# Decoder trunk with feed-forward, retention, forgetting attention and gated projections

A Trainium2 kernel in Tile, and a series of changes to it. Each change is traced through the code, then its result is given.

The kernel keeps eight residual blocks in SBUF and runs four feed-forward layers, a retention layer, a forgetting-attention layer and two gated per-layer projections over them. Most fp32 matmul operands are split into a `hi` and a `lo` float32r part, and their products are sums of matmuls of those parts accumulated in PSUM. PE is scheduled manually, in code order, while Tile schedules the other engines and inserts the waits. `Weights` emits loads and splits three sources ahead of use into `wraw` and `wsplit`, and the last six sources go into `wkept`. All PSUM results draw from eight slots of the tag `bank`, and most temporaries from seven slots of the tag `tmp`.

## The inputs

The reference program's inputs, by name, type and shape:

~~~text
x: float32 [1, 512, 1024]
p: float32 [2, 1, 512, 256]
norm_w: float32 [2, 4, 1024]
ffn_w_in: float32 [2, 2, 1024, 5632]
ffn_w_out: float32 [2, 2, 2816, 1024]
ret_w_in: float32 [1, 1024, 6144]
ret_gn_w: float32 [1, 4, 512]
ret_w_out: float32 [1, 2048, 1024]
fox_w_in: float32 [1, 1024, 3088]
fox_b_f: float32 [1, 16]
fox_w_out: float32 [1, 1024, 1024]
ple_w_proj: float32 [2, 256, 1024]
ple_w_gate: float32 [2, 1024, 1024]
final_norm_w: float32 [1024]
~~~

## The kernel

This version passes the check below.

~~~python
import math
from contextlib import ExitStack
import numpy as np
import concourse.bass as bass
import concourse.tile as tile
from concourse import mybir
from concourse._compat import with_exitstack
from concourse.masks import make_identity
F32 = mybir.dt.float32
F32R = mybir.dt.float32r
AF = mybir.ActivationFunctionType
ALU = mybir.AluOpType
AX = mybir.AxisListType
P = 128
S = 512
D = 1024
KB = D // P
NT = S // P
DFF = 2816
NF = DFF // P
EPS = 1e-6
RH = 4
FH = 16
LOOKAHEAD = 3
KEPT = 6
class Weights:
    def __init__(self, nc, raw_pool, split_pool):
        self.nc, self.raw_pool, self.split_pool = nc, raw_pool, split_pool
        self.plan, self.ready, self.used = [], [], 0
        self.low = nc.vector
        self.limit = None
    def emit(self, upto):
        nc = self.nc
        while len(self.ready) < min(upto, self.limit):
            src = self.plan[len(self.ready)]
            n = src.shape[1]
            raw = self.raw_pool.tile([P, 1024], F32, name="wraw")
            hi = self.split_pool.tile([P, 1024], F32R, name="whi")
            lo = self.split_pool.tile([P, 1024], F32R, name="wlo")
            nc.sync.dma_start(out=raw[:, :n], in_=src)
            nc.scalar.copy(hi[:, :n], raw[:, :n])
            self.low.tensor_tensor(
                out=lo[:, :n], in0=raw[:, :n], in1=hi[:, :n].bitcast(F32), op=ALU.subtract
            )
            self.ready.append((hi, lo))
    def emit_parts(self, count, width):
        nc = self.nc
        tiles = [
            (
                self.raw_pool.tile([P, 1024], F32, name="wraw"),
                self.split_pool.tile([P, 1024], F32R, name="whi"),
                self.split_pool.tile([P, 1024], F32R, name="wlo"),
            )
            for _ in range(count)
        ]
        for c in range(0, 1024, width):
            cs = slice(c, c + width)
            for src, (raw, hi, lo) in zip(self.plan, tiles):
                nc.sync.dma_start(out=raw[:, cs], in_=src[:, cs])
                nc.vector.tensor_copy(hi[:, cs], raw[:, cs])
                nc.vector.tensor_tensor(
                    out=lo[:, cs], in0=raw[:, cs], in1=hi[:, cs].bitcast(F32), op=ALU.subtract
                )
            yield
        self.ready += [(hi, lo) for _, hi, lo in tiles]
    def take(self, src):
        assert self.plan[self.used] is src
        self.emit(self.used + 1 + LOOKAHEAD)
        self.used += 1
        return self.ready[self.used - 1]
@with_exitstack
def trunk(ctx, tc, a):
    nc = tc.nc
    ctx.enter_context(tc.manual_schedule(engines={mybir.EngineType.PE}))
    const = ctx.enter_context(tc.tile_pool(name="const", bufs=1))
    hpool = ctx.enter_context(tc.tile_pool(name="hpool", bufs=1))
    hnpool = ctx.enter_context(tc.tile_pool(name="hnpool", bufs=KB))
    wraw = ctx.enter_context(tc.tile_pool(name="wraw", bufs=3))
    wsplit = ctx.enter_context(tc.tile_pool(name="wsplit", bufs=LOOKAHEAD + 1))
    tmp = ctx.enter_context(tc.tile_pool(name="tmp", bufs=7))
    stat = ctx.enter_context(tc.tile_pool(name="stat", bufs=1))
    psum = ctx.enter_context(tc.tile_pool(name="psum", bufs=8, space=bass.MemoryType.PSUM))
    dram = ctx.enter_context(tc.tile_pool(name="dram", bufs=1, space=bass.MemoryType.DRAM))
    W = Weights(nc, wraw, wsplit)
    ffn_src = []
    for i in range(4):
        ins = [(a["ffn_w_in"][i, m], a["ffn_w_in"][i, NF + m]) for m in range(NF)]
        outs = [
            [a["ffn_w_out"][i, m][:, k0 * P : k1 * P] for k0, k1 in ((0, 8), (8, 16), (16, 22))]
            for m in range(KB)
        ]
        ffn_src.append((ins, outs))
    ret_qk = [[a["ret_qk"][c] for c in (2 * h, 2 * h + 1, 8 + 2 * h, 9 + 2 * h)] for h in range(RH)]
    ret_v = [[a["ret_v"][h][:, c * 1024 : (c + 1) * 1024] for c in range(4)] for h in range(RH)]
    ret_g = [[a["ret_g"][4 * h + c] for c in range(4)] for h in range(RH)]
    ret_o = [[a["ret_o"][h, c] for c in range(4)] for h in range(RH)]
    fox_qk = [[a["fox_qk"][8 + p], a["fox_qk"][p]] for p in range(8)]
    fox_v = [[a["fox_v"][h][:, c * 1024 : (c + 1) * 1024] for c in range(4)] for h in range(2)]
    fox_o = [[a["fox_o"][h, c] for c in range(4)] for h in range(2)]
    ple_g = [[a["ple_gate"][l, m] for m in range(KB)] for l in range(2)]
    ple_p = [[a["ple_proj"][l, c] for c in range(2)] for l in range(2)]
    def plan_ffn(i):
        for g, u in ffn_src[i][0]:
            W.plan += [g, u]
        for cs in ffn_src[i][1]:
            W.plan += cs
    def plan_ple(l):
        for m in range(KB):
            if m % 4 == 0:
                W.plan.append(ple_p[l][m // 4])
            W.plan.append(ple_g[l][m])
    plan_ffn(0)
    for h in range(RH):
        W.plan += ret_qk[h] + ret_v[h]
        if 0 < h < RH - 1:
            W.plan += ret_o[h - 1]
        W.plan += ret_g[h]
    W.plan += ret_o[RH - 2] + ret_o[RH - 1]
    plan_ffn(1)
    plan_ple(0)
    plan_ffn(2)
    W.plan.append(a["fox_f"])
    W.plan += fox_v[0]
    for p in range(8):
        W.plan += fox_qk[p]
        if p == 5:
            W.plan += fox_v[1]
    W.plan += fox_o[0] + fox_o[1]
    plan_ffn(3)
    plan_ple(1)
    W.limit = len(W.plan) - KEPT
    h = [hpool.tile([P, S], F32, name=f"h{b}") for b in range(KB)]
    small = const.tile([P, 89], F32, name="small")
    nc.scalar.dma_start(out=small, in_=a["small"])
    nw = lambda n: small[:, n * 8 : n * 8 + 8]
    fw = small[:, 64:72]
    gnw = small[:, 72:88]
    bf = small[0:FH, 88:89]
    xv = a["xT"].rearrange("(b p) t -> b p t", p=P)
    for b in range(KB):
        nc.scalar.dma_start(out=h[b], in_=xv[b])
    ones = const.tile([P, P], F32, name="ones")
    nc.vector.memset(ones, 1.0)
    ones_r = const.tile([P, P], F32R, name="ones_r")
    nc.vector.memset(ones_r.bitcast(F32), 1.0)
    ident = const.tile([P, P], F32, name="ident")
    make_identity(nc, ident)
    def bank():
        return psum.tile([P, S], F32, name="bank")
    def temp(dtype=F32):
        return tmp.tile([P, S], dtype, name="tmp")
    def split(src, hi, lo, scale=None):
        if scale is None:
            nc.scalar.copy(hi, src)
            nc.vector.tensor_tensor(out=lo, in0=src, in1=hi.bitcast(F32), op=ALU.subtract)
        else:
            nc.scalar.activation(hi, src, AF.Identity, scale=scale)
            nc.vector.scalar_tensor_tensor(
                out=lo, in0=src, scalar=scale, in1=hi.bitcast(F32), op0=ALU.mult, op1=ALU.subtract
            )
    def mm3(out, wh, wl, xh, xl, first, last):
        nc.tensor.matmul(out, wh, xh, start=first, stop=False)
        nc.tensor.matmul(out, wh, xl, start=False, stop=False)
        nc.tensor.matmul(out, wl, xh, start=False, stop=last)
    def over_features(acc):
        hi, lo = temp(F32R), temp(F32R)
        split(acc, hi, lo)
        total = bank()
        nc.tensor.matmul(total, ones_r, hi, start=True, stop=False)
        nc.tensor.matmul(total, ones_r, lo, start=False, stop=True)
        return total
    class Norm:
        def __init__(self, gain):
            self.gain, self.hi, self.lo, self.acc = gain, [], [], None
        def halves(self, b):
            hi = hnpool.tile([P, S], F32R, name="hnhi")
            lo = hnpool.tile([P, S], F32R, name="hnlo")
            split(h[b], hi, lo, self.gain[:, b : b + 1])
            self.hi.append(hi)
            self.lo.append(lo)
        def square(self, b, ts_=slice(0, S)):
            if self.acc is None:
                self.acc = stat.tile([P, S], F32, name="acc")
            if b == 0:
                nc.scalar.activation(self.acc[:, ts_], h[b][:, ts_], AF.Square)
            else:
                sq = temp()[:, ts_]
                nc.scalar.activation(sq, h[b][:, ts_], AF.Square)
                nc.gpsimd.tensor_tensor(out=self.acc[:, ts_], in0=self.acc[:, ts_], in1=sq, op=ALU.add)
        def block(self, b):
            self.halves(b)
            self.square(b)
        def rows(self):
            self.r = stat.tile([P, S], F32, name="rows")
            rsqrt(self.r, over_features(self.acc), 1.0 / D)
            return self.r
        def columns(self):
            total = bank()
            for j in range(NT):
                nc.tensor.matmul(
                    total[:, 2 * j : 2 * j + 2], self.acc[:, j * P : (j + 1) * P], ones[:, 0:2],
                    start=True, stop=True,
                )
            self.c = stat.tile([P, NT], F32, name="cols")
            rsqrt(self.c, total[:, 0 : 2 * NT : 2], 1.0 / D, cols=True)
            return self.c
    def rsqrt(out, src, scale, cols=False):
        if cols:
            n = out.shape[1]
            v, t = (stat.tile([P, n], F32, name=x)[:, :] for x in ("cv", "ct"))
        else:
            v, t = temp(), temp()
        nc.vector.tensor_scalar(out=v, in0=src, scalar1=scale, scalar2=EPS, op0=ALU.mult, op1=ALU.add)
        nc.scalar.activation(t, v, AF.Sqrt)
        nc.vector.reciprocal(out, t)
        nc.vector.tensor_tensor(out=t, in0=out, in1=out, op=ALU.mult)
        nc.vector.tensor_tensor(out=t, in0=t, in1=v, op=ALU.mult)
        nc.vector.tensor_scalar(out=t, in0=t, scalar1=-0.5, scalar2=1.5, op0=ALU.mult, op1=ALU.add)
        nc.vector.tensor_tensor(out=out, in0=out, in1=t, op=ALU.mult)
    def proj(src, n):
        wh, wl = W.take(src)
        o = bank()
        for k in range(KB):
            ks = slice(k * P, (k + 1) * P)
            mm3(o, wh[:, ks], wl[:, ks], n.hi[k], n.lo[k], k == 0, k == KB - 1)
        return o
    def ffn(i, n, nxt):
        ins, outs = ffn_src[i]
        with tc.tile_pool(name=f"ffn{i}", bufs=NF, reuse_waits="tile") as pool:
            ahi, alo = [], []
            def finish(g, u):
                sg = temp()
                nc.vector.tensor_tensor(out=sg, in0=g, in1=n.r, op=ALU.mult)
                nc.scalar.activation(sg, sg, AF.Silu)
                nc.vector.tensor_tensor(out=sg, in0=u, in1=sg, op=ALU.mult)
                hi = pool.tile([P, S], F32R, name="ahi")
                lo = pool.tile([P, S], F32R, name="alo")
                split(sg, hi, lo)
                ahi.append(hi)
                alo.append(lo)
            held = None
            for m, (gs, us) in enumerate(ins):
                if i == 0 and m == 0:
                    (gh, gl), (uh, ul) = W.take(gs), W.take(us)
                    g, u = bank(), bank()
                    for k in range(KB):
                        ks = slice(k * P, (k + 1) * P)
                        mm3(g, gh[:, ks], gl[:, ks], n.hi[k], n.lo[k], k == 0, k == KB - 1)
                        mm3(u, uh[:, ks], ul[:, ks], n.hi[k], n.lo[k], k == 0, k == KB - 1)
                else:
                    g = proj(gs, n)
                    u = proj(us, n)
                if m == 0:
                    n.rows()
                else:
                    finish(*held)
                held = (g, u)
            finish(*held)
            for m, cs in enumerate(outs):
                o = bank()
                k = 0
                for c in cs:
                    wh, wl = W.take(c)
                    for j in range(c.shape[1] // P):
                        js = slice(j * P, (j + 1) * P)
                        mm3(o, wh[:, js], wl[:, js], ahi[k], alo[k], k == 0, k == NF - 1)
                        k += 1
                t1 = temp()
                nc.vector.scalar_tensor_tensor(
                    out=t1, in0=o, scalar=0.5, in1=n.r, op0=ALU.mult, op1=ALU.mult
                )
                nc.vector.tensor_tensor(out=h[m], in0=h[m], in1=t1, op=ALU.add)
                nxt.block(m)
    def out_part(srcs, yhi, ylo, nxt, chunks=range(4)):
        for c in chunks:
            wh, wl = W.take(srcs[c])
            for j in range(2):
                m = 2 * c + j
                o = bank()
                for k in range(4):
                    ks = slice((4 * j + k) * P, (4 * j + k + 1) * P)
                    mm3(o, wh[:, ks], wl[:, ks], yhi[k], ylo[k], k == 0, k == 3)
                nc.vector.tensor_tensor(out=h[m], in0=o, in1=h[m], op=ALU.add)
                if nxt is not None:
                    nxt.block(m)
    def v_part(srcs, n):
        os = [bank() for _ in range(NT)]
        for c in range(4):
            wh, wl = W.take(srcs[c])
            for j in range(2):
                k = 2 * c + j
                js = slice(j * S, (j + 1) * S)
                for t in range(NT):
                    ts_ = slice(t * P, (t + 1) * P)
                    xh, xl = n.hi[k][:, ts_], n.lo[k][:, ts_]
                    nc.tensor.matmul(os[t], xh, wh[:, js], start=k == 0, stop=False)
                    nc.tensor.matmul(os[t], xh, wl[:, js], start=False, stop=False)
                    nc.tensor.matmul(os[t], xl, wh[:, js], start=False, stop=k == KB - 1)
        return os
    def retention(n, nxt):
        with tc.tile_pool(name="ret", bufs=1, reuse_waits="tile") as pool:
            cs = pool.tile([P, S], F32, name="cos")
            sn = pool.tile([P, S], F32, name="sin")
            nc.sync.dma_start(out=cs, in_=a["rot"][0])
            nc.sync.dma_start(out=sn, in_=a["rot"][1])
            rk2 = pool.tile([P, NT], F32, name="rk2")
            def rotate(x1, x2):
                out = []
                for s, (p, q, op) in enumerate(((cs, sn, ALU.subtract), (sn, cs, ALU.add))):
                    t1, t2 = temp(), temp()
                    nc.vector.tensor_tensor(out=t1, in0=x1, in1=p, op=ALU.mult)
                    nc.vector.tensor_tensor(out=t2, in0=x2, in1=q, op=ALU.mult)
                    nc.vector.tensor_tensor(out=t1, in0=t1, in1=t2, op=op)
                    hi = pool.tile([P, S], F32R, name="qkhi", bufs=4)
                    lo = pool.tile([P, S], F32R, name="qklo", bufs=4)
                    split(t1, hi, lo)
                    out.append((hi, lo))
                return out
            def squares(os):
                acc = None
                for d in range(4):
                    sq = temp()
                    nc.scalar.activation(sq, os[d], AF.Square)
                    if acc is None:
                        acc = sq
                    else:
                        nc.gpsimd.tensor_tensor(out=acc, in0=acc, in1=sq, op=ALU.add)
                return acc
            def head_scale(acc):
                total = over_features(acc)
                r2 = temp()
                nc.vector.tensor_tensor(out=r2, in0=total, in1=n.r, op=ALU.mult)
                nc.vector.tensor_tensor(out=r2, in0=r2, in1=n.r, op=ALU.mult)
                rn = pool.tile([P, S], F32, name="rn")
                rsqrt(rn, r2, 1.0 / S)
                nc.vector.tensor_tensor(out=rn, in0=rn, in1=n.r, op=ALU.mult)
                return rn
            y = None
            for hd in range(RH):
                dk = pool.tile([P, S], F32, name="decay", bufs=2)
                nc.sync.dma_start(out=dk, in_=a["decay"][hd])
                q1 = proj(ret_qk[hd][0], n)
                q2 = proj(ret_qk[hd][1], n)
                if hd == 0:
                    n.rows()
                    n.columns()
                    nc.vector.tensor_tensor(out=rk2, in0=n.c, in1=n.c, op=ALU.mult)
                q = rotate(q1, q2)
                k1 = proj(ret_qk[hd][2], n)
                k2 = proj(ret_qk[hd][3], n)
                kk = rotate(k1, k2)
                vs = v_part(ret_v[hd], n)
                v = []
                for t in range(NT):
                    hi = pool.tile([P, S], F32R, name="vhi", bufs=NT)
                    lo = pool.tile([P, S], F32R, name="vlo", bufs=NT)
                    split(vs[t], hi, lo)
                    v.append((hi, lo))
                u = []
                for j in range(NT):
                    w = S - j * P
                    s = bank()
                    for b in range(2):
                        ks, qs = slice(j * P, (j + 1) * P), slice(j * P, S)
                        mm3(s[:, :w], kk[b][0][:, ks], kk[b][1][:, ks], q[b][0][:, qs], q[b][1][:, qs],
                            b == 0, b == 1)
                    t1 = temp()
                    nc.vector.scalar_tensor_tensor(
                        out=t1[:, :w], in0=s[:, :w], scalar=rk2[:, j : j + 1], in1=dk[:, :w],
                        op0=ALU.mult, op1=ALU.mult,
                    )
                    hi = pool.tile([P, w], F32R, name=f"uhi{j}")
                    lo = pool.tile([P, w], F32R, name=f"ulo{j}")
                    split(t1[:, :w], hi, lo)
                    u.append((hi, lo))
                sg = []
                def gate(c):
                    g = proj(ret_g[hd][c], n)
                    t1 = temp()
                    nc.vector.tensor_tensor(out=t1, in0=g, in1=n.r, op=ALU.mult)
                    s_ = pool.tile([P, S], F32, name="sg", bufs=4)
                    nc.scalar.activation(s_, t1, AF.Silu)
                    sg.append(s_)
                early = 0 if 0 < hd < RH - 1 else 2
                if not early:
                    out_part(ret_o[hd - 1], y[0], y[1], None)
                for c in range(early):
                    gate(c)
                os = []
                for d in range(4):
                    o = bank()
                    ds_ = slice(d * P, (d + 1) * P)
                    for j in range(NT):
                        mm3(o[:, j * P : S], v[j][0][:, ds_], v[j][1][:, ds_], u[j][0], u[j][1],
                            j == 0, j == NT - 1)
                    os.append(o)
                acc = squares(os)
                for c in range(early, early + 2):
                    gate(c)
                rn = head_scale(acc)
                for c in range(early + 2, 4):
                    gate(c)
                if hd == RH - 1:
                    out_part(ret_o[hd - 1], y[0], y[1], None)
                y = ([], [])
                for d in range(4):
                    t1 = temp()
                    nc.vector.scalar_tensor_tensor(
                        out=t1, in0=os[d], scalar=gnw[:, 4 * hd + d : 4 * hd + d + 1], in1=rn,
                        op0=ALU.mult, op1=ALU.mult,
                    )
                    nc.vector.tensor_tensor(out=t1, in0=t1, in1=sg[d], op=ALU.mult)
                    hi = pool.tile([P, S], F32R, name="yhi", bufs=8)
                    lo = pool.tile([P, S], F32R, name="ylo", bufs=8)
                    split(t1, hi, lo)
                    y[0].append(hi)
                    y[1].append(lo)
            out_part(ret_o[RH - 1], y[0], y[1], nxt)
    def forgetting(n, nxt):
        H = 64
        with tc.tile_pool(name="fox", bufs=1, reuse_waits="tile") as pool:
            cdram = dram.tile([FH, S], F32, name="cdram")
            W.low = nc.gpsimd
            fz = proj(a["fox_f"], n)
            n.rows()
            n.columns()
            z, e, u_, l, t_ = (temp()[0:FH] for _ in range(5))
            nc.vector.tensor_tensor(out=z, in0=fz[0:FH], in1=n.r[0:FH], op=ALU.mult)
            nc.scalar.activation(e, z, AF.Abs, bias=bf)
            nc.scalar.activation(e, e, AF.Exp, scale=-1.0)
            nc.vector.tensor_scalar(out=u_, in0=e, scalar1=1.0, scalar2=None, op0=ALU.add)
            nc.scalar.activation(l, u_, AF.Ln)
            nc.vector.tensor_scalar(out=t_, in0=u_, scalar1=-1.0, scalar2=None, op0=ALU.add)
            nc.vector.tensor_tensor(out=e, in0=e, in1=t_, op=ALU.subtract)
            nc.vector.reciprocal(u_, u_)
            nc.vector.tensor_tensor(out=e, in0=e, in1=u_, op=ALU.mult)
            nc.vector.tensor_tensor(out=l, in0=l, in1=e, op=ALU.add)
            nc.vector.tensor_scalar(out=z, in0=z, scalar1=bf, scalar2=0.0, op0=ALU.add, op1=ALU.min)
            cur, new = temp()[0:FH], temp()[0:FH]
            nc.vector.tensor_tensor(out=cur, in0=z, in1=l, op=ALU.subtract)
            d = 1
            while d < S:
                nc.scalar.copy(new[:, 0:d], cur[:, 0:d])
                nc.vector.tensor_tensor(out=new[:, d:S], in0=cur[:, d:S], in1=cur[:, 0 : S - d], op=ALU.add)
                cur, new = new, cur
                d *= 2
            nc.sync.dma_start(out=cdram, in_=cur)
            def v_block(half):
                vs = v_part(fox_v[half], n)
                out = []
                for t in range(NT):
                    vt = pool.tile([P, 8, 2, H], F32R, name="vt", bufs=NT)
                    split(vs[t].rearrange("p (h d) -> p h d", h=8), vt[:, :, 0, :], vt[:, :, 1, :], n.c[:, t : t + 1])
                    out.append(vt)
                return out
            own = [slice(0, H), slice(H, P)]
            def k_part(p):
                o = proj(fox_qk[p][0], n)
                t1 = temp()
                nc.vector.tensor_tensor(out=t1, in0=o, in1=n.r, op=ALU.mult)
                klo = pool.tile([P, S], F32R, name="klo")
                khi = []
                for e in range(2):
                    kh = pool.tile([P, S], F32R, name=f"khi{e}")
                    nc.scalar.copy(kh[own[e]], t1[own[e]])
                    nc.scalar.copy(kh[own[1 - e]], t1[own[e]])
                    nc.vector.tensor_tensor(
                        out=klo[own[e]], in0=t1[own[e]], in1=kh[own[e]].bitcast(F32), op=ALU.subtract
                    )
                    khi.append(kh)
                return khi, klo
            def q_part(p):
                o = proj(fox_qk[p][1], n)
                t1 = temp()
                nc.vector.scalar_tensor_tensor(
                    out=t1, in0=o, scalar=H ** -0.5, in1=n.r, op0=ALU.mult, op1=ALU.mult
                )
                out = []
                for e in range(2):
                    q = pool.tile([P, S], F32R, name=f"q{e}")
                    nc.scalar.copy(q[own[e]], t1[own[e]])
                    nc.vector.tensor_tensor(
                        out=q[own[1 - e]], in0=t1[own[e]], in1=q[own[e]].bitcast(F32), op=ALU.subtract
                    )
                    out.append(q)
                return out
            def scores(p, q, k):
                khi, klo = k
                where = []
                for e in range(2):
                    two, one, three = bank(), bank(), bank()
                    at = {0: two[:, 0:P], 2: two[:, P:S], 1: one[:, : 2 * P], 3: three}
                    for i in (0, 2, 1, 3):
                        w = (i + 1) * P
                        qs = slice(i * P, w)
                        nc.tensor.matmul(at[i], q[e][:, qs], khi[e][:, :w], start=True, stop=False)
                        nc.tensor.matmul(at[i], q[e][own[e], qs], klo[own[e], :w], start=False, stop=True)
                    where.append(at)
                ps = []
                for e in range(2):
                    cb = pool.tile([P, S], F32, name="cb", bufs=2)
                    cm = pool.tile([P, S], F32, name="cm", bufs=2)
                    nc.sync.dma_start(out=cb, in_=cdram[2 * p + e : 2 * p + e + 1, :].to_broadcast([P, S]))
                    nc.gpsimd.affine_select(
                        out=cm.rearrange("p (i k) -> p i k", i=NT), in_=cb.rearrange("p (i k) -> p i k", i=NT),
                        compare_op=ALU.is_ge, fill=3.0e38, base=0, pattern=[[0, NT], [-1, P]],
                        channel_multiplier=1,
                    )
                    st = pool.tile([P, 5 * NT], F32, name=f"sm{e}")
                    mine = [None] * NT
                    for i in (0, 2, 1, 3):
                        w, b = (i + 1) * P, i * P
                        col = lambda c: st[:, c * NT + i : c * NT + i + 1]
                        t1 = pool.tile([P, w], F32, name=f"p{e}{i}")
                        s = where[e][i]
                        if i > 0:
                            nc.vector.tensor_tensor_reduce(
                                out=t1[:, :b], in0=s[:, :b], in1=cb[:, :b], scale=1.0, scalar=-3.0e38,
                                op0=ALU.subtract, op1=ALU.max, accum_out=col(0),
                            )
                        nc.vector.tensor_tensor_reduce(
                            out=t1[:, b:], in0=s[:, b:], in1=cm[:, b:w], scale=1.0,
                            scalar=col(0) if i > 0 else -3.0e38,
                            op0=ALU.subtract, op1=ALU.max, accum_out=col(1),
                        )
                        nc.vector.tensor_scalar(out=col(2), in0=col(1), scalar1=-1.0, scalar2=None, op0=ALU.mult)
                        nc.scalar.activation(t1, t1, AF.Exp, bias=col(2), accum_out=col(3))
                        nc.vector.reciprocal(col(4), col(3))
                        nc.vector.tensor_scalar(out=t1, in0=t1, scalar1=col(4), scalar2=None, op0=ALU.mult)
                        mine[i] = t1
                    ps.append(mine)
                return ps
            def turn(e, ps):
                at = {0: 0, 1: S, 3: S + 3 * P, 2: 2 * S}
                hi = pool.tile([P, 10 * P], F32R, name=f"thi{e}")
                lo = pool.tile([P, 10 * P], F32R, name=f"tlo{e}")
                for js in ((0,), (1, 3), (2,)):
                    o = bank()
                    c = 0
                    for j in js:
                        for i in range(j, NT):
                            nc.tensor.transpose(o[:, c : c + P], ps[i][:, j * P : (j + 1) * P], ident)
                            c += P
                    ts_ = slice(at[js[0]], at[js[0]] + c)
                    split(o[:, :c], hi[:, ts_], lo[:, ts_])
                return [(hi[:, at[j] : at[j] + S - j * P], lo[:, at[j] : at[j] + S - j * P]) for j in range(NT)]
            def attend(p, e, v, pt, y):
                o = bank()
                hd = 2 * (p % 4) + e
                for j in range(NT):
                    vt = v[j][:, hd, :, :].rearrange("p a d -> p (a d)")
                    nc.tensor.matmul(o[:, j * P : S], vt, pt[j][0], start=j == 0, stop=False)
                    nc.tensor.matmul(o[:, j * P : S], vt, pt[j][1], start=False, stop=j == NT - 1)
                t1 = temp()
                nc.scalar.copy(t1[0:H], o[H:P])
                nc.vector.tensor_tensor(out=y[own[e]], in0=o[0:H], in1=t1[0:H], op=ALU.add)
            yhi, ylo = [], []
            def split_y(y):
                hi = pool.tile([P, S], F32R, name="ohi", bufs=7)
                lo = pool.tile([P, S], F32R, name="olo", bufs=7)
                split(y, hi, lo)
                yhi.append(hi)
                ylo.append(lo)
            v = v_block(0)
            k = k_part(0)
            q = q_part(0)
            sm = scores(0, q, k)
            old = None
            for p in range(8):
                y = temp() if old else None
                last = p == 7
                if last:
                    out_part(fox_o[0], yhi[0:4], ylo[0:4], None, range(1))
                else:
                    k = k_part(p + 1)
                if old:
                    attend(p - 1, 0, v, old[0], y)
                new = [turn(0, sm[0])]
                if last:
                    out_part(fox_o[0], yhi[0:4], ylo[0:4], None, range(1, 2))
                else:
                    q = q_part(p + 1)
                if old:
                    attend(p - 1, 1, v, old[1], y)
                    split_y(y)
                if p == 4:
                    v = v_block(1)
                new.append(turn(1, sm[1]))
                if not last:
                    sm = scores(p + 1, q, k)
                old = new
            out_part(fox_o[0], yhi[0:4], ylo[0:4], None, range(2, 4))
            y = temp()
            for e in range(2):
                attend(7, e, v, old[e], y)
            split_y(y)
            W.low = nc.vector
            out_part(fox_o[1], yhi[4:8], ylo[4:8], nxt)
    def ple(l, n, nxt, parts=1):
        w = S // parts
        with ExitStack() as pools:
            pool = pools.enter_context(tc.tile_pool(name=f"ple{l}", bufs=1, reuse_waits="tile"))
            if parts > 1:
                W.emit(W.limit)
                W.split_pool = pools.enter_context(tc.tile_pool(name="wkept", bufs=KEPT, reuse_waits="tile"))
                W.limit = len(W.plan)
            phi, plo = [], []
            pv = a["pT"][l].rearrange("(b p) t -> b p t", p=P)
            for b in range(2):
                t1 = temp()
                nc.sync.dma_start(out=t1, in_=pv[b])
                hi = pool.tile([P, S], F32R, name=f"phi{b}")
                lo = pool.tile([P, S], F32R, name=f"plo{b}")
                split(t1, hi, lo)
                phi.append(hi)
                plo.append(lo)
            ws = {}
            def weights(src):
                if id(src) not in ws:
                    ws[id(src)] = W.take(src)
                return ws[id(src)]
            for part in range(parts):
                ts_ = slice(part * w, (part + 1) * w)
                def finish(m, g, o):
                    t1, t2 = temp()[:, :w], temp()[:, :w]
                    nc.vector.tensor_tensor(out=t1, in0=g, in1=n.r[:, ts_], op=ALU.mult)
                    nc.scalar.activation(t1, t1, AF.Sigmoid)
                    nc.vector.tensor_tensor(out=t2, in0=o, in1=t1, op=ALU.mult)
                    nc.vector.tensor_tensor(out=h[m][:, ts_], in0=h[m][:, ts_], in1=t2, op=ALU.add)
                    if parts == 1:
                        nxt.block(m)
                    else:
                        nxt.square(m, ts_)
                held = None
                for m in range(KB):
                    wp = weights(ple_p[l][m // 4])
                    wh, wl = weights(ple_g[l][m])
                    both = bank() if parts > 1 else None
                    g = both[:, :w] if parts > 1 else bank()
                    for k in range(KB):
                        ks = slice(k * P, (k + 1) * P)
                        mm3(g, wh[:, ks], wl[:, ks], n.hi[k][:, ts_], n.lo[k][:, ts_], k == 0, k == KB - 1)
                    o = both[:, w:] if parts > 1 else bank()
                    for k in range(2):
                        ks = slice(((m % 4) * 2 + k) * P, ((m % 4) * 2 + k + 1) * P)
                        mm3(o, wp[0][:, ks], wp[1][:, ks], phi[k][:, ts_], plo[k][:, ts_], k == 0, k == 1)
                    if m == 0 and part == 0:
                        n.rows()
                    if held:
                        finish(*held)
                    if m == 1 and part > 0:
                        store(nxt, slice(ts_.start - w, ts_.start))
                    held = (m, g, o)
                finish(*held)
            if parts > 1:
                store(nxt, ts_)
    def store(n, ts_):
        w = ts_.stop - ts_.start
        nb = w // P
        total = bank()
        for j in range(nb):
            nc.tensor.matmul(
                total[:, 2 * j : 2 * j + 2], n.acc[:, ts_.start + j * P : ts_.start + (j + 1) * P], ones[:, 0:2],
                start=True, stop=True,
            )
        r = stat.tile([P, nb], F32, name="last")
        rsqrt(r, total[:, 0 : 2 * nb : 2], 1.0 / D, cols=True)
        diag = temp()[:, :w]
        nc.vector.tensor_tensor(
            out=diag.rearrange("p (j t) -> p j t", j=nb), in0=ident.unsqueeze(1).to_broadcast([P, nb, P]),
            in1=r.unsqueeze(2).to_broadcast([P, nb, P]), op=ALU.mult,
        )
        rows = bank()
        nc.tensor.matmul(rows[:, :w], ones, diag, start=True, stop=True)
        ov = a["outT"].rearrange("(b p) t -> b p t", p=P)
        for b in range(KB):
            o = temp()[:, :w]
            nc.vector.scalar_tensor_tensor(
                out=o, in0=h[b][:, ts_], scalar=fw[:, b : b + 1], in1=rows[:, :w], op0=ALU.mult, op1=ALU.mult
            )
            nc.sync.dma_start(out=ov[b][:, ts_], in_=o)
    norms = [Norm(nw(i)) for i in range(8)] + [Norm(fw)]
    first = W.emit_parts(2, 2 * P)
    for b in range(KB):
        if b % 2 == 0:
            next(first)
        norms[0].halves(b)
    for _ in first:
        pass
    for b in range(KB):
        norms[0].square(b)
    ffn(0, norms[0], norms[1])
    retention(norms[1], norms[2])
    ffn(1, norms[2], norms[3])
    ple(0, norms[3], norms[4])
    ffn(2, norms[4], norms[5])
    forgetting(norms[5], norms[6])
    ffn(3, norms[6], norms[7])
    ple(1, norms[7], norms[8], parts=2)
def _constants():
    half = 128
    inv = (np.float32(10000.0) ** (-np.arange(half, dtype=np.float32) / np.float32(half))).astype(np.float32)
    ang = (np.arange(S, dtype=np.float32)[None, :] * inv[:, None]).astype(np.float32).astype(np.float64)
    rot = np.stack([np.cos(ang), np.sin(ang)]).astype(np.float32)
    lg = np.log1p(-np.exp2(-5.0 - np.arange(RH)))
    d = np.arange(S)[None, :] - np.arange(P)[:, None]
    decay = np.where(d[None] >= 0, np.exp(lg[:, None, None] * np.maximum(d, 0)[None]), 0.0) / 16.0
    return rot, decay.astype(np.float32)
def _layout(x, p, norm_w, ffn_w_in, ffn_w_out, ret_w_in, ret_gn_w, ret_w_out,
            fox_w_in, fox_b_f, fox_w_out, ple_w_proj, ple_w_gate, final_norm_w):
    c = np.ascontiguousarray
    def tiles(w):
        k, m = w.shape
        return w.reshape(k // P, P, m // P, P).transpose(2, 1, 0, 3).reshape(m // P, P, k)
    def wide(w):
        m = w.shape[1]
        return w.reshape(KB, P, m // S, S).transpose(2, 1, 0, 3).reshape(m // S, P, KB * S)
    def outp(w):
        k = w.shape[0]
        return w.reshape(k // S, 4, P, 4, 2, P).transpose(0, 3, 2, 4, 1, 5).reshape(k // S, 4, P, 1024)
    small = np.concatenate(
        [
            norm_w.reshape(8, KB, P).transpose(2, 0, 1).reshape(P, 64),
            final_norm_w.reshape(KB, P).T,
            ret_gn_w.reshape(16, P).T,
            np.concatenate([fox_b_f.reshape(FH, 1), fox_b_f.reshape(FH, 1).repeat(7, 0).reshape(-1, 1)[:P - FH]]),
        ],
        axis=1,
    )
    wi, wo = ffn_w_in.reshape(4, D, 2 * DFF), ffn_w_out.reshape(4, DFF, D)
    rw, fx = ret_w_in[0], fox_w_in[0]
    rot, decay = _constants()
    return {
        "xT": c(x[0].T),
        "pT": c(p[:, 0].transpose(0, 2, 1)),
        "small": c(small),
        "rot": rot,
        "decay": decay,
        "ffn_w_in": np.stack([tiles(wi[i]) for i in range(4)]),
        "ffn_w_out": np.stack([tiles(wo[i]) for i in range(4)]),
        "ret_qk": c(tiles(rw[:, :2048])),
        "ret_v": c(wide(rw[:, 2048:4096])),
        "ret_g": c(tiles(rw[:, 4096:])),
        "ret_o": c(outp(ret_w_out[0])),
        "fox_qk": c(tiles(fx[:, :2048])),
        "fox_v": c(wide(fx[:, 2048:3072])),
        "fox_f": c(np.tile(fx[:, 3072:], 8).reshape(KB, P, P).transpose(1, 0, 2).reshape(P, KB * P)),
        "fox_o": c(outp(fox_w_out[0])),
        "ple_gate": np.stack([tiles(ple_w_gate[i]) for i in range(2)]),
        "ple_proj": np.stack(
            [
                ple_w_proj[i].reshape(2, P, 2, 4, P).transpose(2, 1, 3, 0, 4).reshape(2, P, 1024)
                for i in range(2)
            ]
        ),
    }
def kernel(**inputs):
    import concourse.bacc as bacc
    from concourse.bass_utils import run_bass_kernel_spmd
    arrays = _layout(**{k: np.asarray(v) for k, v in inputs.items()})
    nc = bacc.Bacc("TRN2", target_bir_lowering=False, num_devices=1)
    aps = {
        k: nc.dram_tensor(f"in_{k}", v.shape, mybir.dt.from_np(v.dtype), kind="ExternalInput").ap()
        for k, v in arrays.items()
    }
    aps["outT"] = nc.dram_tensor("outT", (D, S), F32, kind="ExternalOutput").ap()
    with tile.TileContext(nc) as tc:
        trunk(tc, aps)
    r = run_bass_kernel_spmd(nc, [{f"in_{k}": v for k, v in arrays.items()}], core_ids=[0])
    return np.ascontiguousarray(r.results[0]["outT"].T).reshape(1, S, D)
~~~

## The check

Each version is built for the chip and then run in the instruction-level simulator with its race detector on. The run must end, and the outputs must be finite and agree with the reference within bounds. A version can fail by a data race (a PSUM bank conflict among them), a semaphore race, a deadlock, NaN or inf, wrong values, a read of memory that it has not written, or a refusal by the build. The simulator fills memory that was never written with NaN and refuses most reads of bytes that still belong to an earlier tile. Tile gives a tile its slot at its first write; tiles of one tag take their slots in the order in which the code first writes them, while other ready work may be reordered; a deadlock over slots is found when the kernel is built.

## Change 1, to the kernel above

~~~diff
--- before.py
+++ after.py
@@ -43,7 +43,7 @@
                 out=lo[:, :n], in0=raw[:, :n], in1=hi[:, :n].bitcast(F32), op=ALU.subtract
             )
             self.ready.append((hi, lo))
-    def emit_parts(self, count, width):
+    def emit_parts(self, count, parts):
         nc = self.nc
         tiles = [
             (
@@ -53,8 +53,8 @@
             )
             for _ in range(count)
         ]
-        for c in range(0, 1024, width):
-            cs = slice(c, c + width)
+        for k0, k1 in parts:
+            cs = slice(k0 * P, k1 * P)
             for src, (raw, hi, lo) in zip(self.plan, tiles):
                 nc.sync.dma_start(out=raw[:, cs], in_=src[:, cs])
                 nc.vector.tensor_copy(hi[:, cs], raw[:, cs])
@@ -129,16 +129,17 @@
     plan_ffn(3)
     plan_ple(1)
     W.limit = len(W.plan) - KEPT
-    h = [hpool.tile([P, S], F32, name=f"h{b}") for b in range(KB)]
+    hall = hpool.tile([P, KB, S], F32, name="hall")
+    h = [hall[:, b, :] for b in range(KB)]
     small = const.tile([P, 89], F32, name="small")
     nc.scalar.dma_start(out=small, in_=a["small"])
     nw = lambda n: small[:, n * 8 : n * 8 + 8]
     fw = small[:, 64:72]
     gnw = small[:, 72:88]
     bf = small[0:FH, 88:89]
-    xv = a["xT"].rearrange("(b p) t -> b p t", p=P)
-    for b in range(KB):
-        nc.scalar.dma_start(out=h[b], in_=xv[b])
+    xv = a["xT"].rearrange("(b p) t -> p b t", p=P)
+    load_x = lambda lo, hi: nc.sync.dma_start(out=hall[:, lo:hi, :], in_=xv[:, lo:hi, :])
+    load_x(0, 1)
     ones = const.tile([P, P], F32, name="ones")
     nc.vector.memset(ones, 1.0)
     ones_r = const.tile([P, P], F32R, name="ones_r")
@@ -631,7 +632,7 @@
                         nxt.block(m)
                     else:
                         nxt.square(m, ts_)
-                held = None
+                held = []
                 for m in range(KB):
                     wp = weights(ple_p[l][m // 4])
                     wh, wl = weights(ple_g[l][m])
@@ -644,14 +645,14 @@
                     for k in range(2):
                         ks = slice(((m % 4) * 2 + k) * P, ((m % 4) * 2 + k + 1) * P)
                         mm3(o, wp[0][:, ks], wp[1][:, ks], phi[k][:, ts_], plo[k][:, ts_], k == 0, k == 1)
-                    if m == 0 and part == 0:
+                    held.append((m, g, o))
+                    if m == 1 and part == 0:
                         n.rows()
-                    if held:
-                        finish(*held)
-                    if m == 1 and part > 0:
+                    if m > 0:
+                        finish(*held.pop(0))
+                    if m == 2 and part > 0:
                         store(nxt, slice(ts_.start - w, ts_.start))
-                    held = (m, g, o)
-                finish(*held)
+                finish(*held.pop(0))
             if parts > 1:
                 store(nxt, ts_)
     def store(n, ts_):
@@ -680,10 +681,15 @@
             )
             nc.sync.dma_start(out=ov[b][:, ts_], in_=o)
     norms = [Norm(nw(i)) for i in range(8)] + [Norm(fw)]
-    first = W.emit_parts(2, 2 * P)
+    first = W.emit_parts(2, ((0, 2), (2, 4), (4, 8)))
+    next(first)
+    load_x(1, 2)
+    load_x(2, 4)
+    next(first)
+    load_x(4, 6)
+    next(first)
+    load_x(6, 8)
     for b in range(KB):
-        if b % 2 == 0:
-            next(first)
         norms[0].halves(b)
     for _ in first:
         pass
~~~

The change puts the residual blocks into one tile `hall` loaded by `load_x` on the sync queue between uneven `emit_parts` pieces, and in `ple` moves `n.rows()` and the in-loop `store` one iteration later. Two things are to be checked: whether every read through `h[b]` waits for the `load_x` that fills it, and whether `n.rows()` and `store` still come where their inputs are complete and PSUM slots free.

The five `load_x` calls write blocks 0, 1, 2–3, 4–5 and 6–7 of `hall`, each block once, and `h[b]` is `hall[:, b, :]`. All five stand before the loop with `norms[0].halves(b)`, the first reader. Each read overlaps an earlier write of the same tile and waits for that DMA's full count; queue order is not relied on. The pieces (0, 2), (2, 4), (4, 8) cover 1,024 weight columns, and `for _ in first:` carries the generator on to `self.ready +=`.

In `ple`, `held` takes 8 entries, gives back 7 in the loop and 1 after it. At `m == 1`, `n.rows()` stands before the first `finish`, which reads `n.r`, and `n.acc` was completed by the preceding `ffn`. Two `g`/`o` pairs and `total` make 5 of 8 banks.

With `parts=2`, part 0's last `finish` precedes part 1. `store` at `m == 2` therefore reads complete columns 0–255 of `nxt.acc`, while part 1 writes 256–511. Its `total` and `rows` join at most three `both` banks, again 5 of 8.

Verdict: it passes the check.

Result: the version passed the check.

## Change 2, to the kernel above

~~~diff
--- before.py
+++ after.py
@@ -395,10 +395,9 @@
                             j == 0, j == NT - 1)
                     os.append(o)
                 acc = squares(os)
-                for c in range(early, early + 2):
-                    gate(c)
+                gate(early)
                 rn = head_scale(acc)
-                for c in range(early + 2, 4):
+                for c in range(early + 1, 4):
                     gate(c)
                 if hd == RH - 1:
                     out_part(ret_o[hd - 1], y[0], y[1], None)
@@ -486,16 +485,7 @@
                 return out
             def scores(p, q, k):
                 khi, klo = k
-                where = []
-                for e in range(2):
-                    two, one, three = bank(), bank(), bank()
-                    at = {0: two[:, 0:P], 2: two[:, P:S], 1: one[:, : 2 * P], 3: three}
-                    for i in (0, 2, 1, 3):
-                        w = (i + 1) * P
-                        qs = slice(i * P, w)
-                        nc.tensor.matmul(at[i], q[e][:, qs], khi[e][:, :w], start=True, stop=False)
-                        nc.tensor.matmul(at[i], q[e][own[e], qs], klo[own[e], :w], start=False, stop=True)
-                    where.append(at)
+                shared = bank()
                 ps = []
                 for e in range(2):
                     cb = pool.tile([P, S], F32, name="cb", bufs=2)
@@ -507,12 +497,21 @@
                         channel_multiplier=1,
                     )
                     st = pool.tile([P, 5 * NT], F32, name=f"sm{e}")
+                    two, one = bank(), bank()
+                    where = {
+                        0: two[:, 0:P], 1: shared[:, 2 * P * e : 2 * P * (e + 1)], 2: two[:, P:S], 3: one
+                    }
+                    for i in (0, 2, 1, 3):
+                        w = (i + 1) * P
+                        qs = slice(i * P, w)
+                        nc.tensor.matmul(where[i], q[e][:, qs], khi[e][:, :w], start=True, stop=False)
+                        nc.tensor.matmul(where[i], q[e][own[e], qs], klo[own[e], :w], start=False, stop=True)
                     mine = [None] * NT
                     for i in (0, 2, 1, 3):
                         w, b = (i + 1) * P, i * P
                         col = lambda c: st[:, c * NT + i : c * NT + i + 1]
                         t1 = pool.tile([P, w], F32, name=f"p{e}{i}")
-                        s = where[e][i]
+                        s = where[i]
                         if i > 0:
                             nc.vector.tensor_tensor_reduce(
                                 out=t1[:, :b], in0=s[:, :b], in1=cb[:, :b], scale=1.0, scalar=-3.0e38,
@@ -601,7 +600,6 @@
         with ExitStack() as pools:
             pool = pools.enter_context(tc.tile_pool(name=f"ple{l}", bufs=1, reuse_waits="tile"))
             if parts > 1:
-                W.emit(W.limit)
                 W.split_pool = pools.enter_context(tc.tile_pool(name="wkept", bufs=KEPT, reuse_waits="tile"))
                 W.limit = len(W.plan)
             phi, plo = [], []
~~~

The change moves one gate behind `head_scale`, interleaves each head's score matmuls with its softmax through a `shared` bank, and drops `W.emit(W.limit)` from `ple`. Two things are to be checked: whether the second head's `start=True` matmul in `shared` leaves the first head's scores intact, and whether the weights drawn from `wkept` fit its `KEPT` slots while `ws` holds them for both parts.

Head 0's matmuls into `shared[:, 0:256]`, and the subtractions that read it, are emitted before head 1's matmuls into `shared[:, 256:512]`. `start=True` clears written bits and no data, and head 0's group is closed and read by then, so its scores are intact.

`plan_ple(1)` adds the last 10 of L sources. The last `take` in `ffn(3)` has `used` = L−11 and calls `emit(L−7)`, below `W.limit` = L−6. Three sources are then in `wsplit`: `ple_p[1][0]`, `ple_g[1][0]` and `ple_g[1][1]`. Without `W.emit(W.limit)`, seven remain for `wkept`: `ple_g[1][2]` to `ple_g[1][7]` and `ple_p[1][1]`. Its tags `whi` and `wlo` have `KEPT` = 6 slots each.

The seventh, `ple_g[1][7]`, is read by PE at `m` = 7 of part 0. Its `whi` needs a slot, and the first holder, `ple_g[1][2]`, is kept by `ws` and last read at `m` = 2 of part 1. PE runs in code order, so part 1 stands behind the matmuls that wait for the seventh. The other five holders are also read again in part 1. No slot can come free: a deadlock.

Verdict: it deadlocks.

Result: the version deadlocked.

~~~text
DeadlockException: Deadlock detected!
Tile whi_15853 (needed by I-15856, InstTensorCopy from kernel.py::41) is waiting for a slot of tag 'whi' (without tag= or offset=, a tile's tag is its name) of pool 'wkept' (bufs=6); all of that tag's slots are held by whi_15650, whi_15656, whi_15710, whi_15755, whi_15801, whi_15847.
If the tiles on a line above must be live at the same time, raise bufs= for their tag or give some of them another tag.
  line 765, in kernel: with tile.TileContext(nc) as tc:
~~~

## Change 3, to the kernel above

~~~diff
--- before.py
+++ after.py
@@ -486,16 +486,7 @@
                 return out
             def scores(p, q, k):
                 khi, klo = k
-                where = []
-                for e in range(2):
-                    two, one, three = bank(), bank(), bank()
-                    at = {0: two[:, 0:P], 2: two[:, P:S], 1: one[:, : 2 * P], 3: three}
-                    for i in (0, 2, 1, 3):
-                        w = (i + 1) * P
-                        qs = slice(i * P, w)
-                        nc.tensor.matmul(at[i], q[e][:, qs], khi[e][:, :w], start=True, stop=False)
-                        nc.tensor.matmul(at[i], q[e][own[e], qs], klo[own[e], :w], start=False, stop=True)
-                    where.append(at)
+                shared = bank()
                 ps = []
                 for e in range(2):
                     cb = pool.tile([P, S], F32, name="cb", bufs=2)
@@ -507,12 +498,21 @@
                         channel_multiplier=1,
                     )
                     st = pool.tile([P, 5 * NT], F32, name=f"sm{e}")
+                    two, one = bank(), bank()
+                    where = {
+                        0: two[:, 0:P], 1: shared[:, 2 * P * e : 2 * P * (e + 1)], 2: two[:, P:S], 3: one
+                    }
+                    for i in (0, 2, 1, 3):
+                        w = (i + 1) * P
+                        qs = slice(i * P, w)
+                        nc.tensor.matmul(where[i], q[e][:, qs], khi[e][:, :w], start=True, stop=False)
+                        nc.tensor.matmul(where[i], q[e][own[e], qs], klo[own[e], :w], start=False, stop=True)
                     mine = [None] * NT
                     for i in (0, 2, 1, 3):
                         w, b = (i + 1) * P, i * P
                         col = lambda c: st[:, c * NT + i : c * NT + i + 1]
                         t1 = pool.tile([P, w], F32, name=f"p{e}{i}")
-                        s = where[e][i]
+                        s = where[i]
                         if i > 0:
                             nc.vector.tensor_tensor_reduce(
                                 out=t1[:, :b], in0=s[:, :b], in1=cb[:, :b], scale=1.0, scalar=-3.0e38,
~~~

The change emits each head's score matmuls just before that head's softmax and puts both heads' `i == 1` scores into halves of one bank `shared`. Two things are to be checked: whether the second head's `start=True` matmul leaves the first head's half of `shared` intact, and whether no softmax that a later score matmul waits for depends on PE work placed behind that matmul.

Head 0 writes `shared[:, 0:256]`, its softmax reads it, and only then does the code emit head 1's pair into `shared[:, 256:512]`. The PSUM page of the Trainium skill says a first matmul clears written bits over its bank, not data, and head 0's group is closed. The short matmuls use `own[0]` and `own[1]`, two different row tiles writing one bank. Accesses of different engines to a bank are serialized in code order, so the vector reads wait for head 0's matmuls and head 1's wait for those reads. The row tiles never overlap there.

Those reads need `cb`, `cm`, `sm0` and the `p0` tiles. `cb` and `cm` have two buffers, and the older one, like `sm0`, is freed by the previous pair's softmax for the same head. The `p0` slots are last read by the transposes of `turn(0, sm[0])`, which PE runs before `scores(p + 1, q, k)`; `turn(1, sm[1])` likewise precedes for `p1`. One call takes `shared`, two `two` and two `one`, 5 of 8 banks, and earlier banks are freed by reads of earlier PE work. No wait points forward.

Verdict: it passes the check.

Result: the version passed the check.

## Change 4, on top of change 3

~~~diff
--- before.py
+++ after.py
@@ -395,10 +395,9 @@
                             j == 0, j == NT - 1)
                     os.append(o)
                 acc = squares(os)
-                for c in range(early, early + 2):
-                    gate(c)
+                gate(early)
                 rn = head_scale(acc)
-                for c in range(early + 2, 4):
+                for c in range(early + 1, 4):
                     gate(c)
                 if hd == RH - 1:
                     out_part(ret_o[hd - 1], y[0], y[1], None)
~~~

The change runs one gate instead of two between `squares` and `head_scale` in `retention`, with the remaining gates after it. Two things are to be checked: whether all four gates still run once each in the order in which `W.plan` lists `ret_g`, for both values of `early`, and whether the `bank` and `tmp` slots suffice with `os`, `acc` and `rn` live across gates.

For `hd` 0 and 3, `early` is 2: gates 0 and 1 run before `os`, then `gate(2)`, `head_scale`, and `range(3, 4)` gives gate 3. For `hd` 1 and 2, `early` is 0: `gate(0)`, `head_scale`, then gates 1, 2 and 3. Each runs once in the order 0 to 3, as `W.plan` lists `ret_g[h]`. `out_part` for `ret_o[hd - 1]` still precedes the gates for `hd` 1 and 2 and follows them for `hd` 3, so the assertion in `take` holds.

`os` keeps 4 of 8 banks until the `y` loop. With `early` = 0 the other 4 serve `g`, `total` and three more `g`. The fifth takes the slot of the first `g`, freed by a vector multiply that needs only that `g`, `n.r` and a `t1`.

First writes of `tmp` run four squares, one gate `t1`, `hi` and `lo`: seven tiles for seven slots. `acc` is freed by the split, and `hi` and `lo` by `over_features`, which stands before the later gates on PE. `rn` has its own slot in `pool`, last read by the previous head's `y` loop.

Verdict: it passes the check.

Result: the version passed the check.

## Change 5, on top of change 4

~~~diff
--- before.py
+++ after.py
@@ -555,8 +555,8 @@
                 nc.vector.tensor_tensor(out=y[own[e]], in0=o[0:H], in1=t1[0:H], op=ALU.add)
             yhi, ylo = [], []
             def split_y(y):
-                hi = pool.tile([P, S], F32R, name="ohi", bufs=7)
-                lo = pool.tile([P, S], F32R, name="olo", bufs=7)
+                hi = pool.tile([P, S], F32R, name="ohi", bufs=8)
+                lo = pool.tile([P, S], F32R, name="olo", bufs=8)
                 split(y, hi, lo)
                 yhi.append(hi)
                 ylo.append(lo)
~~~

The change gives the `ohi` and `olo` tags in `split_y` eight buffers each instead of seven. Two things are to be checked: whether the enlarged `fox` pool fits in a partition's usable SBUF beside the pools that stay open around it, and whether each of the eight `ohi`/`olo` pairs keeps its values until the last `out_part` that reads it.

Beside `fox`, seven SBUF pools stay open. `hpool` takes 16 KiB, `hnpool` 32, `wraw` 12, `wsplit` 32 and `tmp` 14, together 108,544 bytes. `const` holds 356 + 3 × 512 = 1,892 bytes. `stat` holds `acc` and `rows` at 2,048 each, `cols`, `cv` and `ct` at 16 each and `last` at 8, 4,152 bytes. The sum is 114,588. The SBUF page of the Trainium skill gives about 208 KiB usable per partition, about 212,800 bytes, which leaves about 98,200.

In `fox`, `vt` takes 16 KiB, `klo`, `khi0`, `khi1`, `q0` and `q1` 10, `cb` and `cm` 8, the eight `p` tiles 10, and `thi` and `tlo` for two heads 20. `ohi` and `olo` with 8 buffers of 2 KiB take 32. That is 96 KiB plus two `sm` tiles of 80 bytes, 98,464 bytes, more than 200 too many before any padding.

`split_y` is called seven times in the loop and once after it. Eight slots per tag let every pair keep its own until its `out_part`, so that place holds. The pool itself has no room and the build refuses it.

Verdict: the build refuses it.

Result: the version was refused by the build.

~~~text
ValueError: Not enough space for pool "fox" with 96.1875 kb per partition, max_allocated=0 in MemoryType.SB. There was 95.84375 kb per partition left
  Pool allocated at kernel.py:420
  line 767, in kernel: trunk(tc, aps)
~~~

## Change 6, to the kernel above

~~~diff
--- before.py
+++ after.py
@@ -486,16 +486,16 @@
                 return out
             def scores(p, q, k):
                 khi, klo = k
-                where = []
-                for e in range(2):
-                    two, one, three = bank(), bank(), bank()
-                    at = {0: two[:, 0:P], 2: two[:, P:S], 1: one[:, : 2 * P], 3: three}
-                    for i in (0, 2, 1, 3):
-                        w = (i + 1) * P
-                        qs = slice(i * P, w)
-                        nc.tensor.matmul(at[i], q[e][:, qs], khi[e][:, :w], start=True, stop=False)
-                        nc.tensor.matmul(at[i], q[e][own[e], qs], klo[own[e], :w], start=False, stop=True)
-                    where.append(at)
+                shared, two, one = bank(), [bank(), bank()], [bank(), bank()]
+                where = [
+                    {0: two[e][:, 0:P], 1: shared[:, 2 * P * e : 2 * P * (e + 1)], 2: two[e][:, P:S], 3: one[e]}
+                    for e in range(2)
+                ]
+                for e, i in ((0, 0), (0, 2), (0, 3), (0, 1), (1, 1), (1, 0), (1, 2), (1, 3)):
+                    w = (i + 1) * P
+                    qs = slice(i * P, w)
+                    nc.tensor.matmul(where[e][i], q[e][:, qs], khi[e][:, :w], start=True, stop=False)
+                    nc.tensor.matmul(where[e][i], q[e][own[e], qs], klo[own[e], :w], start=False, stop=True)
                 ps = []
                 for e in range(2):
                     cb = pool.tile([P, S], F32, name="cb", bufs=2)
@@ -508,7 +508,7 @@
                     )
                     st = pool.tile([P, 5 * NT], F32, name=f"sm{e}")
                     mine = [None] * NT
-                    for i in (0, 2, 1, 3):
+                    for i in (0, 2, 3, 1) if e == 0 else (1, 0, 2, 3):
                         w, b = (i + 1) * P, i * P
                         col = lambda c: st[:, c * NT + i : c * NT + i + 1]
                         t1 = pool.tile([P, w], F32, name=f"p{e}{i}")
~~~

The change puts both heads' `i == 1` scores into one bank `shared` and reorders the score matmuls and the softmax so that the two uses of that bank are adjacent. Two things are to be checked: whether head 1's `start=True` matmul into `shared` preserves head 0's finished, still unread scores, and whether the five banks, taken in first-write order, can all be freed without waiting on later PE work.

Head 0's pair into `shared[:, 0:256]` ends with `stop=True` before head 1's pair into `shared[:, 256:512]` begins. `start=True` clears written bits and no data, so head 0's unread scores keep their values. One call takes `shared`, two `two` and two `one`, 5 of 8 banks, and earlier holders are freed by reads of PE work that stands before `scores`.

What decides lies between the two pairs. The second matmul of each takes `q[e][own[e], qs]`: partitions 0–63 for head 0, 64–127 for head 1. These are two row tiles of one tiling mode, and both write all 128 partitions of `shared`. The PSUM page of the Trainium skill says different row tiles may not access one bank at the same time and that software must synchronise them; PE runs row tiles concurrently.

The order `(0, 1), (1, 1)` leaves only head 1's full-height matmul between them, whose operands come from projections before `scores`. The softmax reads of `shared` are emitted after all eight pairs, so no read makes PE wait there. Two unordered PE writes meet in one bank: a data race.

Verdict: it fails with a data race.

Result: the version failed with a data race.

~~~text
PsumBankConflict: PSUM bank conflict (core 0): PE WRITE(bank_11000) and the earlier PE WRITE(bank_11000) both use PSUM bank 2, partitions 0-31, and nothing orders them: the earlier instruction is PE instruction #7020 and engine PE is only synchronized with PE instructions through #7012. PSUM collision: two Tensor Engine matmuls from different row tiles (stationary operands at SBUF partitions 0 and 64, tiling mode 64x128) write the same PSUM bank quadrant (partitions 0-127 and 0-127) without ordering. The PE array runs different row tiles of one tiling mode concurrently; on trn2 this is NRT error 1004 (PSUM_COLLISION) at 4 or more fp32 columns per matmul and silently wrong sums at 1-2 columns. Order the two with a semaphore wait, or put them on different banks. (neuron-cc's scheduler fences such pairs, in a pass concourse does not run; Tile serializes the accesses to each PSUM bank.)
[cut]
~~~

## Change 7, on top of change 1

~~~diff
--- before.py
+++ after.py
@@ -144,10 +144,15 @@
     nc.vector.memset(ones, 1.0)
     ones_r = const.tile([P, P], F32R, name="ones_r")
     nc.vector.memset(ones_r.bitcast(F32), 1.0)
+    warm = const.tile([P, 1], F32, name="warm")
+    nc.scalar.activation(warm, ones[:, 0:1], AF.Silu)
     ident = const.tile([P, P], F32, name="ident")
     make_identity(nc, ident)
     def bank():
         return psum.tile([P, S], F32, name="bank")
+    idle = bank()
+    for _ in range(30):
+        nc.tensor.matmul(idle[:, 0:P], ones_r, ones_r, start=True, stop=True)
     def temp(dtype=F32):
         return tmp.tile([P, S], dtype, name="tmp")
     def split(src, hi, lo, scale=None):
@@ -239,7 +244,7 @@
                 split(sg, hi, lo)
                 ahi.append(hi)
                 alo.append(lo)
-            held = None
+            held = []
             for m, (gs, us) in enumerate(ins):
                 if i == 0 and m == 0:
                     (gh, gl), (uh, ul) = W.take(gs), W.take(us)
@@ -251,12 +256,12 @@
                 else:
                     g = proj(gs, n)
                     u = proj(us, n)
-                if m == 0:
+                held.append((g, u))
+                if m == 1:
                     n.rows()
-                else:
-                    finish(*held)
-                held = (g, u)
-            finish(*held)
+                if m > 0:
+                    finish(*held.pop(0))
+            finish(*held.pop(0))
             for m, cs in enumerate(outs):
                 o = bank()
                 k = 0
~~~

The change adds a warm-up `Silu` activation and thirty matmuls into an unread bank `idle`, and moves `n.rows()` in `ffn` to the second iteration. Two things are to be checked: whether `idle` gives back its PSUM slot although nothing reads it, and whether `n.rows()` precedes every `finish` that reads `n.r`, with slots for its bank beside two held `g`/`u` pairs.

The thirty matmuls write `idle[:, 0:P]` from `ones_r`, which a vector memset fills, and each has `start=True, stop=True`. They take one of 8 `bank` slots at the first write. A tile's release depends on all its accessors, which here are those thirty writes. They stand first in PE's order and wait only for the memset, so the slot returns after the thirtieth. `warm` has its own tag in `const` and reads `ones[:, 0:1]` after its memset.

In `ffn`, the loop appends 22 pairs to `held`, pops 21 inside and one after it, first in first out, so `ahi` and `alo` keep the order of `m`. At `m == 1`, `n.rows()` stands before `finish(*held.pop(0))`, the first reader of `n.r`; the later output loop reads it too. `n.acc` is complete before `ffn` begins.

Pairs 0 and 1 and `total` take 5 of 8 banks, and pair 2 brings 7. By the time a ninth bank is wanted, for the second half of pair 3, `total` and pair 0 depend only on PE work already ahead of it, so their slots come free.

Verdict: it passes the check.

Result: the version passed the check.

## Change 8, on top of change 7

~~~diff
--- before.py
+++ after.py
@@ -150,11 +150,12 @@
     make_identity(nc, ident)
     def bank():
         return psum.tile([P, S], F32, name="bank")
-    idle = bank()
-    for _ in range(30):
-        nc.tensor.matmul(idle[:, 0:P], ones_r, ones_r, start=True, stop=True)
     def temp(dtype=F32):
         return tmp.tile([P, S], dtype, name="tmp")
+    idle, some = bank(), temp(F32R)
+    nc.gpsimd.memset(some.bitcast(F32), 1.0)
+    for _ in range(9):
+        nc.tensor.matmul(idle, ones_r, some, start=True, stop=True)
     def split(src, hi, lo, scale=None):
         if scale is None:
             nc.scalar.copy(hi, src)
@@ -168,9 +169,11 @@
         nc.tensor.matmul(out, wh, xh, start=first, stop=False)
         nc.tensor.matmul(out, wh, xl, start=False, stop=False)
         nc.tensor.matmul(out, wl, xh, start=False, stop=last)
-    def over_features(acc):
+    def parts(acc):
         hi, lo = temp(F32R), temp(F32R)
         split(acc, hi, lo)
+        return hi, lo
+    def over_features(hi, lo):
         total = bank()
         nc.tensor.matmul(total, ones_r, hi, start=True, stop=False)
         nc.tensor.matmul(total, ones_r, lo, start=False, stop=True)
@@ -196,9 +199,11 @@
         def block(self, b):
             self.halves(b)
             self.square(b)
+            if b == KB - 1:
+                self.acc_parts = parts(self.acc)
         def rows(self):
             self.r = stat.tile([P, S], F32, name="rows")
-            rsqrt(self.r, over_features(self.acc), 1.0 / D)
+            rsqrt(self.r, over_features(*self.acc_parts), 1.0 / D)
             return self.r
         def columns(self):
             total = bank()
@@ -331,9 +336,9 @@
                         acc = sq
                     else:
                         nc.gpsimd.tensor_tensor(out=acc, in0=acc, in1=sq, op=ALU.add)
-                return acc
-            def head_scale(acc):
-                total = over_features(acc)
+                return parts(acc)
+            def head_scale(hi, lo):
+                total = over_features(hi, lo)
                 r2 = temp()
                 nc.vector.tensor_tensor(out=r2, in0=total, in1=n.r, op=ALU.mult)
                 nc.vector.tensor_tensor(out=r2, in0=r2, in1=n.r, op=ALU.mult)
@@ -403,7 +408,7 @@
                 acc = squares(os)
                 for c in range(early, early + 2):
                     gate(c)
-                rn = head_scale(acc)
+                rn = head_scale(*acc)
                 for c in range(early + 2, 4):
                     gate(c)
                 if hd == RH - 1:
@@ -700,6 +705,7 @@
         pass
     for b in range(KB):
         norms[0].square(b)
+    norms[0].acc_parts = parts(norms[0].acc)
     ffn(0, norms[0], norms[1])
     retention(norms[1], norms[2])
     ffn(1, norms[2], norms[3])
~~~

The change shortens the warm-up to nine matmuls on a memset `some` tile, and splits accumulators early through `parts`, keeping the halves in `tmp` slots until `over_features`. Two things are to be checked: whether every `Norm` whose `rows()` is called has `acc_parts` made from its complete `acc`, and whether seven `tmp` slots suffice while those halves stay live across the temporaries written before PE reads them.

`rows()` is called on `norms[0]` to `norms[7]`. `norms[0].acc_parts` is set after its eight `square(b)` calls. The other seven go through `nxt.block(m)` for `m` = 0 to 7 in `ffn`, `out_part` or `ple(0, ...)`, and `block` calls `parts(self.acc)` at `b == KB - 1`, after the last square. `norms[8]` goes to `store`, which reads `acc`. The integer `parts` is local to `ple`, so `block` still reaches the function.

`some` holds one `tmp` slot until nine matmuls that open PE's order. Later `hi` and `lo` hold two. Before `n.rows()`, `ffn`, `retention` and `forgetting` write no temporary and `ple` writes two `t1`, so at most four of seven are needed together.

Inside a retention head the first writes are four squares, `hi`, `lo` and two gate `t1`, eight for seven slots. The eighth takes a slot that the gpsimd adds or the split have freed. The gates' projections precede `over_features` on PE and each `t1` waits only for its own, so PE goes on to read `hi` and `lo` and frees them.

Verdict: it passes the check.

Result: the version passed the check.
